# A change to a kernel

A Trainium2 kernel in Tile. Each change is traced through the code before it is run; then its result is given, and at the end why.

## The inputs

From the reference program:

~~~python
D_MODEL = 1024
BATCH = 1
SEQ = 512
DEPTH = 2
A_HEADS = 4
A_HEAD_DIM = 128
D_A = A_HEADS * A_HEAD_DIM
CHUNK = 128
B_GROUPS = 4
D_B = D_MODEL - D_A
B_CONV = 3
D_IN_AB = 2 * D_A + 3 * D_B
D_RNN = D_MODEL
LRU_HEADS = 8
LRU_HEAD_DIM = D_RNN // LRU_HEADS
C_CONV = 4
LRU_C = 8.0
N_GROUPS = 4
EXPERTS_PER_GROUP = 8
N_EXPERTS = N_GROUPS * EXPERTS_PER_GROUP
TOP_K = 2
D_EXPERT = 512
MOE_BLOCK = 128
N_EVEN = (DEPTH + 1) // 2
N_ODD = DEPTH // 2
EPS = 1e-6
kernel_name = "hybrid_gmlp_shortconv_rglru_hmoe"
_drawn_inputs = setup_inputs
def setup_inputs(seed: int = 0) -> dict:
    key = jax.random.key(seed)
    ks = jax.random.split(key, 26)
    def nrm(k, shape, scale):
        return jax.random.normal(k, shape, jnp.float32) * scale
    a8 = jax.random.uniform(ks[17], (N_ODD, D_RNN), jnp.float32, 0.9, 0.999)
    a_base = a8 ** (1.0 / LRU_C)
    c_lambda = jnp.log(a_base) - jnp.log1p(-a_base)
    return {
        "x": nrm(ks[0], (BATCH, SEQ, D_MODEL), 1.0),
        "norm_mix_g": 1.0 + nrm(ks[1], (DEPTH, D_MODEL), 0.05),
        "norm_ffn_g": 1.0 + nrm(ks[2], (DEPTH, D_MODEL), 0.05),
        "norm_final_g": 1.0 + nrm(ks[3], (D_MODEL,), 0.05),
        "ab_w_in": nrm(ks[4], (N_EVEN, D_MODEL, D_IN_AB), D_MODEL ** -0.5),
        "a_ln_g": 1.0 + nrm(ks[5], (N_EVEN, D_A), 0.05),
        "a_ws": nrm(ks[6], (N_EVEN, A_HEADS, CHUNK, CHUNK), CHUNK ** -0.5),
        "a_ws_b": 1.0 + nrm(ks[7], (N_EVEN, A_HEADS, CHUNK), 0.1),
        "b_conv_w": nrm(ks[8], (N_EVEN, B_CONV, D_B), B_CONV ** -0.5),
        "ab_w_out": nrm(ks[9], (N_EVEN, D_A + D_B, D_MODEL), (D_A + D_B) ** -0.5),
        "c_w_in": nrm(ks[10], (N_ODD, D_MODEL, 2 * D_RNN), D_MODEL ** -0.5),
        "c_conv_w": nrm(ks[11], (N_ODD, C_CONV, D_RNN), C_CONV ** -0.5),
        "c_conv_b": nrm(ks[12], (N_ODD, D_RNN), 0.01),
        "c_w_a": nrm(ks[13], (N_ODD, LRU_HEADS, LRU_HEAD_DIM, LRU_HEAD_DIM), LRU_HEAD_DIM ** -0.5),
        "c_b_a": nrm(ks[14], (N_ODD, D_RNN), 0.01),
        "c_w_x": nrm(ks[15], (N_ODD, LRU_HEADS, LRU_HEAD_DIM, LRU_HEAD_DIM), LRU_HEAD_DIM ** -0.5),
        "c_b_x": nrm(ks[16], (N_ODD, D_RNN), 0.01),
        "c_lambda": c_lambda,
        "c_w_out": nrm(ks[18], (N_ODD, D_RNN, D_MODEL), D_RNN ** -0.5),
        "moe_w_rg": nrm(ks[19], (DEPTH, D_MODEL, N_GROUPS), D_MODEL ** -0.5),
        "moe_b_rg": nrm(ks[20], (DEPTH, N_GROUPS), 0.01),
        "moe_w_re": nrm(ks[21], (DEPTH, D_MODEL, N_EXPERTS), D_MODEL ** -0.5),
        "moe_b_re": nrm(ks[22], (DEPTH, N_EXPERTS), 0.01),
        "moe_w_gate": nrm(ks[23], (DEPTH, N_EXPERTS, D_MODEL, D_EXPERT), D_MODEL ** -0.5),
        "moe_w_up": nrm(ks[24], (DEPTH, N_EXPERTS, D_MODEL, D_EXPERT), D_MODEL ** -0.5),
        "moe_w_down": nrm(ks[25], (DEPTH, N_EXPERTS, D_EXPERT, D_MODEL), D_EXPERT ** -0.5),
    }
def setup_inputs(seed=0):
    import zlib
    import numpy as np
    out = dict(_drawn_inputs(seed))
    spreads = {}
    factors = {'c_b_a': 31.624, 'c_b_x': 8.0, 'moe_b_rg': 6.356, 'moe_b_re': 3.293}
    for name, (base, spread) in spreads.items():
        noise = np.random.default_rng([zlib.crc32(name.encode()), seed]).standard_normal(out[name].shape)
        drawn = base * np.exp(spread * noise) if base else spread * noise
        out[name] = __import__('jax').numpy.asarray(drawn.astype(out[name].dtype))
    for name, factor in factors.items():
        out[name] = (out[name] * factor).astype(out[name].dtype)
    return out
~~~

## The kernel

This version passes the check below. Parts that the changes do not touch are left out, as marked.

~~~python
from collections import deque
from contextlib import ExitStack
import concourse.bass as bass
import concourse.tile as tile
from concourse import mybir
from concourse._compat import with_exitstack
F32 = mybir.dt.float32
F32R = mybir.dt.float32r
BF = mybir.dt.bfloat16
I32 = mybir.dt.int32
U32 = mybir.dt.uint32
AF = mybir.ActivationFunctionType
OP = mybir.AluOpType
AX = mybir.AxisListType
ENG = mybir.EngineType
P = 128
T = 512
NT = 4
D = 1024
NJ = 8
NE = 32
CAP = 64
NPAIR = NE // 2
NQ = NPAIR // 2
NOV = 16
NPT = NPAIR + NOV // 2
EPS = 1e-6
RING = 9
AHEAD = 5
BIG = 1.0e6
LOW = -3.0e38
@with_exitstack
def hybrid_trunk(ctx: ExitStack, tc: tile.TileContext, x, norm_mix_g, norm_ffn_g, norm_final_g,
# ... lines 34 to 38 left out
    V, A, G, TE, SY = nc.vector, nc.scalar, nc.gpsimd, nc.tensor, nc.sync
    cons = ctx.enter_context(tc.tile_pool(name="cons", bufs=1))
    ringp = ctx.enter_context(tc.tile_pool(name="ring", bufs=RING))
    big = ctx.enter_context(tc.tile_pool(name="big", bufs=1))
    ps = ctx.enter_context(tc.tile_pool(name="ps", bufs=1, space=bass.MemoryType.PSUM))
    ctx.enter_context(tc.manual_schedule())
    def bank(i, name, shape=(P, 512), dtype=F32):
        return ps.tile(list(shape), dtype, tag=f"b{i}", name=name)
    def f(ap):
        return ap.bitcast(F32)
    stream = []
    def units(kind, u, src, slot="w"):
        n = src.shape[1] * src.shape[2] // 2048
        k = src.shape[1] // n
        for i in range(n):
            stream.append((kind, u, src[:, i * k:(i + 1) * k, :], slot))
    def moe_stream(l):
        slots = ["D1"] + ["w"] * RING + ["D0"]
        n = 0
        for i in range(NPAIR):
            for w, k in ((moe_w_gate, NJ), (moe_w_up, NJ), (moe_w_down, 4)):
                for s in range(2):
                    for e in (2 * i, 2 * i + 1):
                        units("moe", e, w[l, e].rearrange("(p j) f -> p j f", j=k)[:, s * k // 2:(s + 1) * k // 2, :],
                              slots[n % len(slots)])
                        n += 1
    Y0 = (4, 5, 6, 7, 0, 1, 2, 3)
    Y1 = tuple(range(NJ))
    def blocks_of(w):
        return w.rearrange("(j p) f -> p j f", p=P)
# ... lines 69 to 75 left out
    for u in (2, 3, 0, 1):
        units("wi1", u, c_w3[:, :, u * 512:(u + 1) * 512])
        if u == 2:
            stream.append(("wax", 0, [w[0].rearrange("h i j -> i h j") for w in (c_w_a, c_w_x)], "C1"))
    for u in range(2):
        units("wo1", u, c_o3[:, :, u * 512:(u + 1) * 512])
    moe_stream(1)
    ring, aside = deque(), deque()
# ... lines 84 to 86 left out
    def prefetch():
        while pos[0] < stop_at[0] and free[stream[pos[0]][3]]:
            _, _, src, slot = stream[pos[0]]
            pos[0] += 1
            free[slot] -= 1
            pool = ringp if slot == "w" else big
            if isinstance(src, list):
                t = pool.tile([P, len(src), src[0].shape[1], src[0].shape[2]], F32, tag=slot, name="w")
                for i, part in enumerate(src):
                    SY.dma_start(t[:, i], part)
            else:
                t = pool.tile([P, src.shape[1], src.shape[2]], F32, tag=slot, name="w")
                SY.dma_start(t, src)
            if slot == "C1":
                aside.append(t)
            else:
                ring.append((t, slot))
    def take(kind, u):
        while stream[pos[1]][3] == "C1":
            pos[1] += 1
        k, v, _, _ = stream[pos[1]]
        assert (k, v) == (kind, u), (k, v, kind, u)
        pos[1] += 1
        t, slot = ring.popleft()
        used.append(slot)
        return t
    used = deque()
    def done(n=1):
        for _ in range(n):
            free[used.popleft()] += 1
        prefetch()
    bg = deque()
    def later(fn, cost=0.6, must=True):
        bg.append((fn, cost, must))
    def pump(budget):
        while bg and budget > 0:
            fn, cost, _ = bg.popleft()
            fn()
            budget -= cost
    def flush():
        while any(must for _, _, must in bg):
            bg.popleft()[0]()
    def buf(k, shape, name, dtype=F32):
        return big.tile([P, *shape], dtype, tag=f"q{k}", name=name)
    rows0 = cons.tile([NJ, P], F32, name="rows0")
    SY.dma_start(rows0, norm_mix_g[0].rearrange("(m p) -> m p", p=P))
    xin = [big.tile([P, 2, D], F32, tag=f"C{i}", name="xin") for i in range(2)]
# ... lines 134 to 136 left out
    rows = cons.tile([P, P], F32, name="rows")
# ... lines 138 to 149 left out
    ji = big.tile([P, P], I32, tag="t21", name="ji")
    G.iota(ji, pattern=[[1, P]], base=0, channel_multiplier=-1)
    iota = cons.tile([P, 256], F32, name="iota")
    G.iota(iota, pattern=[[1, 256]], base=0, channel_multiplier=0, allow_small_or_imprecise_dtypes=True)
    pidx = cons.tile([P, NPT], F32, name="pidx")
    G.iota(pidx, pattern=[[P, NPT]], base=0, channel_multiplier=1, allow_small_or_imprecise_dtypes=True)
    prow = cons.tile([P, NPT + 1], F32, name="prow")
    G.iota(prow, pattern=[[P, NPT + 1]], base=0, channel_multiplier=0, allow_small_or_imprecise_dtypes=True)
    ident = cons.tile([P, P], F32, name="ident")
    V.tensor_scalar(ident, ji, 0.0, None, op0=OP.is_equal)
    one = cons.tile([P, 1], F32, name="one")
    V.memset(one, 1.0)
    dummy = cons.tile([P, 1], F32, name="dummy")
    def warm(func):
        A.activation(dummy, one, func)
    warm(AF.Sqrt)
    gcol = cons.tile([P, 2, NJ], F32, name="gcol")
    ws = big.tile([P, NT, P], F32, tag="t20", name="ws")
    wr = cons.tile([P, 2, NJ, 36], F32, name="wr")
    upper = cons.tile([P, P], BF, name="upper")
    ones = cons.tile([P, P], BF, name="ones")
    e64 = cons.tile([P, NE], BF, name="e64")
    lim = cons.tile([P, NE], F32, name="lim")
    rank4 = cons.tile([P, 4], F32, name="rank4")
    cols = cons.tile([P, P], F32, name="cols")
    bw = big.tile([P, NT, P], F32, tag="sm1", name="bw")
    wst = big.tile([P, NT, P], F32, tag="sm2", name="wst")
    lc = cons.tile([P, 2, 8], F32, name="lc")
    half = cons.tile([P, 16], F32, name="half")
# ... lines 179 to 190 left out
    def late_constants():
        G.affine_select(ws, ws, pattern=[[0, NT], [-1, P]], compare_op=OP.is_ge, fill=0.0, base=0,
                        channel_multiplier=1)
        V.tensor_scalar(upper, ji, 0.0, None, op0=OP.is_gt)
        V.memset(ones, 1.0)
        V.tensor_scalar(e64, iota[:, 0:NE], float(CAP), ident[:, 0:1], op0=OP.mult, op1=OP.mult)
        V.tensor_scalar(lim, iota[:, 0:NE], float(CAP), float(CAP), op0=OP.mult, op1=OP.add)
        V.tensor_scalar(rank4, iota[:, 0:4], -1.0, 4.0, op0=OP.mult, op1=OP.add)
# ... lines 199 to 214 left out
    def lambda_constants(part):
        if part == 0:
            lam["q"] = big.tile([P, 6, 8], F32, tag="lam", name="q")
        ab, ex, w, w2, acc, lo = (lam["q"][:, k] for k in range(6))
        v = cols[:, 72:80]
        if part == 0:
            V.tensor_scalar(ab, v, -1.0, None, op0=OP.mult)
            V.tensor_tensor(ab, ab, v, op=OP.min)
            A.activation(ex, ab, AF.Exp)
            warm(AF.Silu)
            V.tensor_scalar(half, cols[:, 56:72], 0.5, None, op0=OP.mult)
        elif part == 1:
# ... lines 227 to 233 left out
        else:
            for k in (9, 7, 5, 3):
                V.scalar_tensor_tensor(acc, acc, 1.0 / k, w2, op0=OP.add, op1=OP.mult)
            V.scalar_tensor_tensor(acc, acc, 1.0, w, op0=OP.add, op1=OP.mult)
            V.tensor_scalar(lo, v, 0.0, -2.0, op0=OP.min, op1=OP.mult)
            V.scalar_tensor_tensor(lc[:, 0], acc, 4.0, lo, op0=OP.mult, op1=OP.add)
            V.tensor_scalar(lc[:, 1], lc[:, 0], -2.0, None, op0=OP.mult)
    xT = big.tile([P, NJ, T], F32, tag="xres", name="xT")
    def gain_row(r, b0, tag):
        g = big.tile([P, D], F32, tag=tag, name="gain")
        for s in range(2):
            pg = bank(b0 + s, f"pg{s}")
            for i in range(4):
                TE.matmul(pg[:, i * P:(i + 1) * P],
                          ident[:, r + 4 * s + i:r + 4 * s + i + 1].to_broadcast([P, P]), rows,
                          start=True, stop=True)
            A.copy(g[:, s * 512:(s + 1) * 512], pg)
        return g
    def rstd_of(ss, n=NT):
        ms = big.tile([P, 3, n], F32, tag="ms", name="ms", bufs=4)
        V.tensor_scalar(ms[:, 0], ss, 1.0 / D, EPS, op0=OP.mult, op1=OP.add)
        return rsqrt(ms)
    def rsqrt(ms):
        y, t = ms[:, 2], ms[:, 1]
        A.activation(t, ms[:, 0], AF.Sqrt)
        V.reciprocal(y, t)
        V.tensor_tensor(t, y, y, op=OP.mult)
        V.scalar_tensor_tensor(t, t, -0.5, ms[:, 0], op0=OP.mult, op1=OP.mult)
        V.scalar_tensor_tensor(y, t, 1.5, y, op0=OP.add, op1=OP.mult)
        return y
    def square_sums(o, sq, first, last):
        for c in range(NT):
            TE.matmul(o[:, c:c + 1], sq[:, c * P:(c + 1) * P], one, start=first and c == 0,
                      stop=last and c == NT - 1)
    class Normed:
        def __init__(self, rstd, gains, b):
            self.hh = big.tile([P, NJ, T], F32R, tag="A", name="hh")
            self.hl = big.tile([P, NJ, T], F32R, tag="B", name="hl")
            self.gains = gains
            self.row = bank(b, "prow")
            for c in range(NT):
                TE.transpose(self.row[:, c * P:(c + 1) * P], rstd[:, c:c + 1].to_broadcast([P, P]), ident)
            self.h = {}
        def make(self, j):
            if j < NJ:
                h = self.h[j] = buf(j % 2, (T,), "h")
                V.scalar_tensor_tensor(h, xT[:, j, :], self.gains[:, j:j + 1], self.row, op0=OP.mult, op1=OP.mult)
                A.copy(self.hh[:, j, :], h)
            if j:
                V.tensor_tensor(self.hl[:, j - 1, :], self.h[j - 1], f(self.hh)[:, j - 1, :], op=OP.subtract)
        def begin(self):
            self.make(0)
            self.make(1)
            for j in range(2, NJ + 1):
                later(lambda j=j: self.make(j), 1.9)
    def transposed_input():
        pt = bank(0, "pg0", (P, NJ))
        TE.transpose(pt, rows0, ident[0:NJ, 0:NJ])
        gains = cons.tile([P, NJ], F32, name="gains0")
        V.tensor_copy(gains, pt)
        ss = big.tile([P, NT], F32, tag="ss", name="ss")
        for c in range(NT):
            xc = xin[c // 2][:, c % 2, :]
            for s in range(2):
                pt = bank(1 + (2 * c + s) % 4, "pxt", (P, 4, P))
                for i in range(4):
                    TE.transpose(pt[:, i, :], xc[:, (4 * s + i) * P:(4 * s + i + 1) * P], ident)
                V.tensor_copy(xT[:, 4 * s:4 * s + 4, c * P:(c + 1) * P], pt)
            junk = big.tile([P, D], F32, tag="JK"[c % 2], name="junk")
            A.activation(junk, xc, AF.Square, accum_out=ss[:, c:c + 1])
        return Normed(rstd_of(ss), gains, 5)
    par = [0]
    def split(w, lo):
        par[0] += 1
        shape = [P, *w.shape[1:]]
        wh = big.tile(shape, F32R, tag=f"w{par[0] % 2}", name="wh")
        wl = big.tile(shape, F32R, tag=f"w{par[0] % 2 + 2}", name="wl")
        A.copy(wh, w)
        lo.tensor_tensor(wl, w, f(wh), op=OP.subtract)
        return wh, wl
    first = {}
    def ahead(kind, u, lo=V):
        w = take(kind, u)
        first[kind, u] = w, split(w[:, 0, :], lo)
    def unit(kind, u, b0, step, budget=1.9, begin=lambda: None, lo=V, then=lambda: None):
        o = [bank(b0 + m, f"pu{m}") for m in range(4)]
        if (kind, u) not in first:
            ahead(kind, u, lo)
        w, nxt = first.pop((kind, u))
        begin()
        for j in range(NJ):
            wh, wl = nxt
            if j + 1 < NJ:
                if j % 4 == 3:
                    w = take(kind, u)
                nxt = split(w[:, (j + 1) % 4, :], lo)
            else:
                then()
            if j % 4 == 3:
                done()
            step(o, wh, wl, j, j == 0, j == NJ - 1)
            pump(budget)
        flush()
        return o
    def first_out(kind):
        w = take(kind, 0)
        first[kind, 0] = w, split(w[:, :, 0:P], V)
    def columns_of(n):
        def step(o, wh, wl, j, first, last):
            for i, (a, b) in enumerate(((wh, n.hh), (wh, n.hl), (wl, n.hh))):
                for m in range(4):
                    TE.matmul(o[m], a[:, m * P:(m + 1) * P], b[:, j, :], start=first and i == 0, stop=last and i == 2)
        return step
    def rows_of(n):
        def step(o, wh, wl, j, first, last):
            for i, (a, b) in enumerate(((n.hh, wh), (n.hl, wh), (n.hh, wl))):
                for c in range(NT):
                    TE.matmul(o[c], a[:, j, c * P:(c + 1) * P], b, start=first and i == 0, stop=last and i == 2)
        return step
    class Y:
        def __init__(self):
            self.parts = {}
        def part(self, tag, n, i):
            if tag not in self.parts:
                self.parts[tag] = big.tile([P, n, T], F32R, tag=tag, name="y")
            return self.parts[tag][:, i, :]
        def hi(self, j):
            return self.part(f"C{j // 4}", 4, j % 4)
        def lo(self, j):
            return self.part("D0", 4, j) if j < 4 else self.part("JK"[j // 2 - 2], 2, j % 2)
        def put(self, j, y, lo=V):
            A.copy(self.hi(j), y)
            lo.tensor_tensor(self.lo(j), y, f(self.hi(j)), op=OP.subtract)
    def mixer0():
        n = transposed_input()
        y = Y()
        step = columns_of(n)
        o = unit("wi0", 3, 0, step, 2.0, n.begin, then=lambda: ahead("wi0", 4))
        late_constants()
        gc = [buf(m, (T,), "gc") for m in range(4)]
        z = [buf(4 + m, (T + 2,), "z") for m in range(4)]
        for m in range(4):
            V.memset(z[m][:, 0:2], 0.0)
        for m in range(4):
            later(lambda m=m, o=o: A.copy(gc[m], o[m]), 0.3)
        later(columns, 0.6)
        later(lambda: warm(AF.Gelu_apprx_tanh), 0.1)
        o = unit("wi0", 4, 4, step, then=lambda: ahead("wi0", 1))
        def conv(m, k):
            if k == 0:
                V.tensor_scalar(gc[m], z[m][:, 0:T], cols[:, m:m + 1], None, op0=OP.mult)
            else:
                V.scalar_tensor_tensor(gc[m], z[m][:, k:k + T], cols[:, 4 * k + m:4 * k + m + 1], gc[m],
                                       op0=OP.mult, op1=OP.add)
        for m in range(4):
            later(lambda m=m, o=o: V.tensor_tensor(z[m][:, 2:], o[m], gc[m], op=OP.mult))
        for m in range(4):
            for k in range(3):
                later(lambda m=m, k=k: conv(m, k))
        o = unit("wi0", 1, 0, rows_of(n), 2.4, then=lambda: ahead("wi0", 2))
        vn = [buf(4 + c, (T,), "vn") for c in range(NT)]
        st = big.tile([P, NT, 6], F32, tag="st", name="st")
        mv = big.tile([P, NT, 2], F32, tag="mv", name="mv")
        ms = big.tile([P, 3, NT], F32, tag="ms0", name="ms")
        def vstat(c, o=o):
            A.activation(vn[c], o[c], AF.Gelu_apprx_tanh)
            V.bn_stats(st[:, c, :], vn[c])
            V.bn_aggr(mv[:, c, :], st[:, c, :])
        def vnorm():
            V.tensor_scalar(ms[:, 0], mv[:, :, 1], 1.0, EPS, op0=OP.mult, op1=OP.add)
            r = rsqrt(ms)
            for c in range(NT):
                V.tensor_scalar(vn[c], vn[c], mv[:, c, 0:1], r[:, c:c + 1], op0=OP.subtract, op1=OP.mult)
            warm(AF.Gelu_apprx_tanh)
        for c in range(NT):
            later(lambda c=c: vstat(c), 0.7)
        later(vnorm, 1.9)
        o = unit("wi0", 2, 4, step, then=lambda: ahead("wi0", 0))
        mixed = [buf(4 + m, (T,), "mixed") if m < 0 else None for m in range(4)]
        mx = {}
        def gate_b(m, o=o):
            V.tensor_tensor(gc[m], o[m], gc[m], op=OP.mult)
        def mix(m):
            mx[m] = bank(4 + m, f"mx{m}")
            for c in range(NT):
                TE.matmul(mx[m][:, c * P:(c + 1) * P], vn[c][:, m * P:(m + 1) * P], wst[:, m, :],
                          start=True, stop=True)
        def bias(m):
            mixed[m] = buf(4 + m, (T,), "mixed")
            V.scalar_tensor_tensor(mixed[m].rearrange("p (c t) -> p c t", c=NT),
                                   mx[m].rearrange("p (c t) -> p c t", c=NT), cols[:, 12 + m:13 + m],
                                   bw[:, m:m + 1, :].to_broadcast([P, NT, P]), op0=OP.mult, op1=OP.add)
        for m in range(4):
            later(lambda m=m: gate_b(m))
        for m in range(4):
            later(lambda m=m: mix(m), 0.1)
        for m in range(4):
            later(lambda m=m: bias(m))
        for m in range(4):
            later(lambda m=m: y.put(4 + m, gc[m]))
        o = unit("wi0", 0, 0, step, then=lambda: first_out("wo0"))
        def gated(m, o=o):
            if m < 4:
                ug = buf(2 + m % 2, (T,), "ug")
                A.activation(ug, o[m], AF.Gelu_apprx_tanh)
                V.tensor_tensor(mixed[m], mixed[m], ug, op=OP.mult)
            if m:
                y.put(m - 1, mixed[m - 1])
        for m in range(5):
            later(lambda m=m: gated(m), 1.2)
        return y
    def mixer1(rstd):
        n = Normed(rstd, cols[:, 88:96], 4)
        y = Y()
        step = columns_of(n)
        tags = ("t20", "t21", "sm1", "sm2")
        wax = []
        def recurrence(h0, o):
            hs = range(h0, h0 + 4)
            if h0:
                d1 = big.tile([P, 4, T], F32, tag="D1", name="xc")
                xc = {h: d1[:, h - h0, :] for h in hs}
            else:
                jk = [big.tile([P, 2, T], F32, tag=t, name="xc") for t in "JK"]
                xc = {h: jk[h // 2][:, h % 2, :] for h in hs}
            tr, ti, tt = {}, {}, {}
            def conv(h):
                m = h - h0
                A.activation(xc[h], o[m], AF.Identity, scale=cols[:, 40 + h:41 + h], bias=cols[:, 48 + h:49 + h])
                for k in (2, 1, 0):
                    d = 3 - k
                    V.scalar_tensor_tensor(xc[h][:, d:], o[m][:, :T - d], cols[:, 16 + 8 * k + h:17 + 8 * k + h],
                                           xc[h][:, d:], op0=OP.mult, op1=OP.add)
            def gates(h):
                if not wax:
                    wax.append(aside.popleft())
                for g, th in enumerate((tr, ti)):
                    pg = bank(h0 + (h - h0) // 2 * 2 + g, "pgate")
                    TE.matmul(pg, wax[0][:, g, h, :], xc[h], start=True, stop=True)
                    th[h] = buf(2 * (h - h0) + g, (T,), "th")
                    A.activation(th[h], pg, AF.Tanh, scale=0.5, bias=half[:, 8 * g + h:8 * g + h + 1])
            def decay(h):
                tt[h] = big.tile([P, T], F32, tag=tags[h - h0], name="tt")
                A.activation(tt[h], tr[h], AF.Tanh, scale=lc[:, 0, h:h + 1], bias=lc[:, 0, h:h + 1])
                A.activation(tr[h], tr[h], AF.Exp, scale=lc[:, 1, h:h + 1], bias=lc[:, 1, h:h + 1])
                q = tr[h]
                V.tensor_scalar(q, q, 0.5, 0.5, op0=OP.mult, op1=OP.add)
                V.scalar_tensor_tensor(ti[h], ti[h], 1.0, xc[h], op0=OP.add, op1=OP.mult)
                V.scalar_tensor_tensor(xc[h], tt[h], 1.0, q, op0=OP.add, op1=OP.mult)
                V.scalar_tensor_tensor(q, xc[h], 2.0, q, op0=OP.subtract, op1=OP.mult)
                V.tensor_tensor(ti[h], ti[h], q, op=OP.mult)
                V.tensor_scalar(q, q, -2.0, -1.0, op0=OP.mult, op1=OP.add)
            def roots():
                for h in hs:
                    A.activation(tt[h], tt[h], AF.Sqrt)
                warm(AF.Gelu_apprx_tanh if h0 else AF.Exp)
            def scan(h):
                V.scalar_tensor_tensor(ti[h], ti[h], -1.0, tt[h], op0=OP.mult, op1=OP.mult)
                V.tensor_tensor_scan(xc[h], tr[h], ti[h], 0.0, op0=OP.mult, op1=OP.add)
            return conv, gates, decay, roots, scan, xc
        ug = {}
        def gated(h, o, hs):
            if h in hs:
                ug[h] = buf(2 + h % 2, (T,), "ug")
                A.activation(ug[h], o[h % 4], AF.Gelu_apprx_tanh)
                V.tensor_tensor(ug[h], ug[h], hs[h], op=OP.mult)
            if h - 1 in hs:
                y.put(h - 1, ug[h - 1])
        def queue(*slots):
            for slot in slots:
                for i, t in enumerate(slot):
                    later(lambda t=t: t[0](*t[1:]), 1 if i + 1 == len(slot) else 0)
        o = unit("wi1", 2, 0, step, 2.0, n.begin, then=lambda: ahead("wi1", 3, G))
        c, g, d, roots, s, hs0 = recurrence(0, o)
        queue([(warm, AF.Exp), (c, 0)], [(c, 1)], [(g, 0), (c, 2)], [(g, 1), (d, 0)], [(c, 3)], [(g, 2), (d, 1)],
              [(g, 3), (d, 2)], [(d, 3)])
        o = unit("wi1", 3, 4, step, 1, lo=G, then=lambda: ahead("wi1", 0, G))
        roots0, s0 = roots, s
        c, g, d, roots, s, hs1 = recurrence(4, o)
        queue([(c, 4)], [(c, 5)], [(c, 6), (roots0,)], [(c, 7), (s0, 0)], [(g, 4), (s0, 1)], [(g, 5), (s0, 2)], [(g, 6), (s0, 3)], [(g, 7), (d, 4)])
        o = unit("wi1", 0, 0, step, 1, lo=G, then=lambda: ahead("wi1", 1, G))
        queue([(d, 5)], [(d, 6)], [(d, 7)], [], [(roots,)], [(s, 4), (s, 5)], [(s, 6), (s, 7)])
        queue(*[[(gated, m, o, hs0)] for m in range(5)])
        o = unit("wi1", 1, 4, step, 2, lo=G, then=lambda: first_out("wo1"))
        def freed():
            free["D1"] = 1
            prefetch()
        for m in range(4, 9):
            later(lambda m=m, o=o: gated(m, o, hs1), 1.2)
        later(freed, 0)
        return y
    def project(kind, y, js, b0, moe):
        order = [(0, 0), (1, 0), (0, 1), (1, 1)] + [(m, kh) for m in range(2, NJ) for kh in range(2)]
        ws, o = {}, {}
        def piece(n):
            if n == len(order):
                return None
            m, kh = order[n]
            u = m // 4
            if n == 0:
                w, two = first.pop((kind, 0))
                ws[0] = [w, take(kind, 0)]
                return two
            if u not in ws:
                ws[u] = [take(kind, u) for _ in range(2)]
            w = split(ws[u][kh][:, :, m % 4 * P:(m % 4 + 1) * P], V)
            if (m % 4, kh) == (3, 1):
                done(2)
            return w
        nxt = piece(0)
        for n, (m, kh) in enumerate(order):
            wh, wl = nxt
            nxt = piece(n + 1)
            if not kh:
                o[m] = bank(b0 + m % 2, "po")
            for i, (w, part) in enumerate(((wh, y.hi), (wh, y.lo), (wl, y.hi))):
                for kk in range(4):
                    TE.matmul(o[m], w[:, kk, :], part(js[4 * kh + kk]), start=kh + i + kk == 0,
                              stop=(kh, i, kk) == (1, 2, 3))
                if moe and (m, kh, i) == (NJ - 1, 1, 0):
                    moe.sums()
            if n == 0:
                pump(3.5)
            if n == 1:
                pump(1e9)
                if moe:
                    warm(AF.Sqrt)
            if kh:
                V.tensor_tensor(xT[:, m, :], o[m], xT[:, m, :], op=OP.add)
                if m == 0:
                    continue
            if moe and (m > 1 and not kh or (m, kh) == (1, 1)):
                moe.block(m - 1)
        if moe:
            moe.block(NJ - 1)
    class Moe:
        def __init__(self, l, b0):
            self.l = l
            self.b0 = b0
            s1 = big.tile([P, 512], F32, tag="sm1", name="s1")
            self.s2 = big.tile([P, 512], F32, tag="sm2", name="s2")
            self.rt = [big.tile([P, 512], F32, tag=f"t2{k}", name="rt") for k in range(2)]
            self.used = [0, 0]
            self.e12 = s1[:, 0:256].rearrange("p (k c e) -> p k c e", k=2, c=NT)
            self.own = s1[:, 256:384].rearrange("p (c e) -> p c e", c=NT)
            self.eb = big.tile([P, NT, NE], BF, tag="eb", name="eb")
            self.brow = self.sm(36)
            misc = bank(b0 + 2, "misc", (P, 512))
            pb = misc[:, 400:436]
            TE.matmul(pb, ident[:, 124 + l:125 + l].to_broadcast([P, P]), rows[:, 0:36], start=True, stop=True)
            V.tensor_copy(self.brow, pb)
            self.pl = misc[:, 0:144].rearrange("p (c e) -> p c e", c=NT)
            self.ss = misc[:, 144:148]
            self.pr = bank((b0 + 6) % 8, "prank", (P, NT + 1, NE))
            self.sq = None
            self.xh = self.xl = None
            self.st = {}
            self.xt = {}
        def sm(self, *shape):
            n = 1
            for d in shape:
                n *= d
            k = 0 if self.used[0] + n <= 512 else 1
            t = self.rt[k][:, self.used[k]:self.used[k] + n]
            self.used[k] += n
            assert self.used[k] <= 512
            if len(shape) == 1:
                return t
            names = "abcd"[:len(shape)]
            return t.rearrange(f"p ({' '.join(names)}) -> p {' '.join(names)}",
                               **{k: d for k, d in zip(names, shape)})
        def block(self, m):
            sq = buf(m % 2, (T,), "sq")
            A.activation(sq, xT[:, m, :], AF.Square)
            for c in range(NT):
                TE.matmul(self.pl[:, c, :], xT[:, m, c * P:(c + 1) * P], wr[:, self.l, m, :],
                          start=(m == 0 and c == 0), stop=False)
            if m == 0:
                self.acc = big.tile([P, T], F32, tag="t1b", name="acc")
                self.sq = sq
                self.xh = big.tile([P, NT, NJ, P], F32R, tag="A", name="xh")
                self.xl = big.tile([P, NT, NJ, P], F32R, tag="B", name="xl")
            elif m < NJ - 1:
                G.tensor_tensor(self.acc, self.sq if m == 1 else self.acc, sq, op=OP.add)
            else:
                square_sums(self.ss, sq, False, True)
            pt = bank(self.b0 + 3, "ptr")
            for c in range(NT):
                TE.transpose(pt[:, c * P:(c + 1) * P], xT[:, m, c * P:(c + 1) * P], ident)
            def rows_of_block(t):
                return t[:, :, :, 16 * m:16 * m + 16].rearrange("t c j q -> t c q j")
            pt4 = pt.rearrange("t (c q j) -> t c q j", c=NT, j=NJ)
            def parts():
                A.copy(rows_of_block(self.xh), pt4)
                V.tensor_tensor(rows_of_block(self.xl), pt4, rows_of_block(f(self.xh)), op=OP.subtract)
            if m < NJ - 1:
                parts()
            else:
                self.last_parts = parts
        def sums(self):
            square_sums(self.ss, self.acc, False, False)
        def choose(self):
            sm = self.sm
            lg, gm = sm(NT, 36), sm(NT)
            self.rstd = rstd_of(self.ss)
            V.tensor_tensor(lg, self.pl, self.rstd.unsqueeze(2).to_broadcast([P, NT, 36]), op=OP.mult)
            V.tensor_tensor(lg, lg, self.brow[:, None, :].to_broadcast([P, NT, 36]), op=OP.add)
            l3 = lg[:, :, 32:36]
            V.tensor_reduce(gm, l3, op=OP.max, axis=AX.X)
            eq, mx = sm(NT, 4), sm(NT)
            V.tensor_tensor(eq, l3, gm.unsqueeze(2).to_broadcast([P, NT, 4]), op=OP.is_equal)
            V.tensor_tensor(eq, eq, rank4[:, None, :].to_broadcast([P, NT, 4]), op=OP.mult)
            V.tensor_reduce(mx, eq, op=OP.max, axis=AX.X)
            V.tensor_tensor(eq, eq, mx.unsqueeze(2).to_broadcast([P, NT, 4]), op=OP.is_lt)
            for c in range(NT):
                V.scalar_tensor_tensor(self.own[:, c].rearrange("p (g e) -> p g e", g=4),
                                       eq[:, c].unsqueeze(2).to_broadcast([P, 4, 8]), LOW,
                                       lg[:, c, 0:32].rearrange("p (g e) -> p g e", g=4), op0=OP.mult, op1=OP.add)
            v8 = sm(NT, 8)
            ix = big.tile([P, NT, 8], U32, tag="ix", name="ix")
            for c in range(NT):
                V.max(v8[:, c], self.own[:, c])
            for c in range(NT):
                V.max_index(ix[:, c], v8[:, c], self.own[:, c])
            for k in range(2):
                V.tensor_tensor(self.e12[:, k], iota[:, None, 0:NE].to_broadcast([P, NT, NE]),
                                ix[:, :, k:k + 1].to_broadcast([P, NT, NE]), op=OP.is_equal)
            V.tensor_tensor(self.eb, self.e12[:, 0], self.e12[:, 1], op=OP.add)
            for c in range(NT):
                pr = self.pr[:, c, :]
                TE.matmul(pr, ones, e64, start=True, stop=False)
                for cc in range(c):
                    TE.matmul(pr, ones, self.eb[:, cc, :], start=False, stop=False)
                TE.matmul(pr, upper, self.eb[:, c, :], start=False, stop=True)
            self.last_parts()
            top = sm(2, NT)
            for k in range(2):
                V.tensor_scalar(top[:, k], ix[:, :, k], float(CAP), float(CAP), op0=OP.mult, op1=OP.add)
            pk = self.s2[:, 0:256].rearrange("p (k c e) -> p k c e", k=2, c=NT)
            for k in range(2):
                V.tensor_tensor(pk[:, k], self.e12[:, k], self.pr[:, 0:NT], op=OP.mult)
            self.slot, self.over = sm(2, NT), sm(2, NT)
            sl = sm(2, NT)
            V.tensor_reduce(sl, pk, op=OP.add, axis=AX.X)
            V.tensor_tensor(self.over, sl, top, op=OP.is_ge)
            V.scalar_tensor_tensor(self.slot, self.over, BIG, sl, op0=OP.mult, op1=OP.add)
            self.lg, self.gm, self.v8 = lg, gm, v8
        def spread(self, q, c):
            if c == 0:
                self.st[q] = []
                self.at = self.slot
                if q:
                    self.at = big.tile([P, 2, NT], F32, tag="sq", name="at", bufs=2)
                    V.tensor_scalar(self.at, self.slot, -256.0 * q, None, op0=OP.add)
            if c % 2 == 0:
                self.st[q].append(buf(2 * (q % 2) + c // 2, (2, 256), "st", F32R))
            st = self.st[q][c // 2][:, c % 2]
            tmp = big.tile([P, 256], F32, tag="t1a", name="tmp", bufs=2)
            if c == NT - 1 and q == 0:
                tm2 = big.tile([P, 256], F32, tag="t1b", name="tm2")
                G.tensor_scalar(tmp, iota[:, 0:256], self.at[:, 0, c:c + 1], None, op0=OP.is_equal)
                G.tensor_scalar(tm2, iota[:, 0:256], self.at[:, 1, c:c + 1], None, op0=OP.is_equal)
                G.tensor_tensor(st, tmp, tm2, op=OP.add)
            else:
                V.tensor_scalar(tmp, iota[:, 0:256], self.at[:, 0, c:c + 1], None, op0=OP.is_equal)
                V.scalar_tensor_tensor(st, iota[:, 0:256], self.at[:, 1, c:c + 1], tmp, op0=OP.is_equal, op1=OP.add)
        def gather(self, q, j, n=256, st=None):
            if j == 0:
                self.xt[q] = big.tile([P, NJ, n], F32, tag=f"C{q % 2}" if q < NQ else "J", name="xt")
            st = st or (lambda c: self.st[q][c // 2][:, c % 2])
            px = bank((5, 4)[j % 2] if q == 0 else 5, "px", (P, n))
            for c in range(NT):
                TE.matmul(px, self.xh[:, c, j, :], st(c), start=(c == 0), stop=False)
                TE.matmul(px, self.xl[:, c, j, :], st(c), start=False, stop=(c == NT - 1))
            g = gcol[:, self.l, j:j + 1]
            if j % 2 or q == 0:
                A.activation(self.xt[q][:, j, :], px, AF.Copy, scale=g)
            else:
                V.tensor_scalar(self.xt[q][:, j, :], px, g, None, op0=OP.mult)
        def gates(self):
            sm, pr, l3 = self.sm, self.pr, self.lg[:, :, 32:36]
            for cc in range(NT):
                TE.matmul(pr[:, NT, :], ones, self.eb[:, cc, :], start=(cc == 0), stop=(cc == NT - 1))
            ex, d21 = sm(NT, 4), sm(NT)
            V.tensor_tensor(ex, l3, self.gm.unsqueeze(2).to_broadcast([P, NT, 4]), op=OP.subtract)
            V.tensor_tensor(d21, self.v8[:, :, 1], self.v8[:, :, 0], op=OP.subtract)
            A.activation(ex, ex, AF.Exp)
            A.activation(d21, d21, AF.Exp)
            warm(AF.Silu)
            cnt, nb, ends, adj, one32 = sm(NE), sm(NE), sm(NE), sm(NE), sm(NE)
            V.tensor_copy(cnt, pr[:, NT, :])
# ... lines 725 to 757 left out
            self.gp = big.tile([P, 2, 2 * NT, NPT], F32, tag="t1b", name="gp")
# ... lines 759 to 761 left out
            self.po = big.tile([P, 2 * NT, P], F32, tag="J", name="po")
# ... lines 763 to 765 left out
        def extras(self):
            sm, ends = self.sm, self.ends
            self.obf = big.tile([P, NOV], F32, tag="obf", name="obf")
# ... lines 769 to 779 left out
            self.cnt_i = big.tile([1, 1], I32, tag="cnt_i", name="cnt_i")
            V.tensor_copy(self.cnt_i, nit[0:1, 0:1])
        def by_slot(self):
            pgs = bank(6, "pgs", (P, 2, NPT))
            for i in range(2 * NT):
                TE.matmul(pgs, self.po[:, i], self.gp[:, :, i, :], start=(i == 0), stop=(i == 2 * NT - 1))
            self.gs = big.tile([P, 2, NPT], F32, tag="gs", name="gs")
            V.tensor_copy(self.gs, pgs)
        def slot_rows(self):
            self.sr = big.tile([P, 2, T], F32, tag="K", name="sr")
            for k in range(2):
                pb = bank(6 + k, f"psr{k}")
                for c in range(NT):
                    TE.transpose(pb[:, c * P:(c + 1) * P], self.slots[:, k, c:c + 1].to_broadcast([P, P]), ident)
                A.copy(self.sr[:, k], pb)
        def place(self, col):
            sp = big.tile([P, T], F32R, tag="w0", name="sp")
            tmp = big.tile([P, T], F32, tag="t1b", name="tmp")
            V.tensor_scalar(tmp, self.sr[:, 0], col, None, op0=OP.is_equal)
            V.scalar_tensor_tensor(sp, self.sr[:, 1], col, tmp, op0=OP.is_equal, op1=OP.add)
            return sp
        def combine(self, sp, yh, yl, after=None):
            def step(i):
                pc = bank(6 + i % 2, f"pc{i % 2}")
                if self.l:
# ... lines 805 to 813 left out
                if after:
                    after(i, self)
            return [lambda i=i: step(i) for i in range(NJ)]
        def token_rows(self):
            self.rows = big.tile([P, NT, D], F32, tag="xres", name="rows1")
            for c in range(NT):
                G.tensor_tensor(self.rows[:, c, :].rearrange("t (p j) -> t j p", j=NJ), f(self.xh)[:, c],
                                f(self.xl)[:, c], op=OP.add)
        def two(self, o, xt, w, j, first, last, wide):
            for s in range(2):
                TE.matmul(o[64 * s:64 * s + 64, :], xt[:, 64 * s:64 * s + 64], w[s][:, j, wide],
                          start=first, stop=last)
        def experts(self, xt, by, weights, done, between, during=lambda k, j: None, n=4):
            pg, pu = bank(0, "pg"), bank(1, "pu")
            for k, o in enumerate((pg, pu)):
# ... lines 829 to 835 left out
                if k == 0:
                    between(0)
                    sg = big.tile([P, 512], F32, tag="w1", name="sg")
                    A.activation(sg, pg, AF.Silu, scale=by(1))
            hid = big.tile([P, 512], F32, tag="w2", name="hid")
# ... lines 841 to 845 left out
            hT = big.tile([P, 4, P], F32, tag="w3", name="hT")
# ... lines 847 to 859 left out
            between(3)
            yh = [buf(4 + s, (512,), "yh", F32R) for s in range(2)]
            yl = [buf(6 + s, (512,), "yl", F32R) for s in range(2)]
            for s in range(2):
                A.activation(yh[s], pd[s], AF.Copy, scale=by(0))
                V.scalar_tensor_tensor(yl[s], pd[s], by(0), f(yh[s]), op0=OP.mult, op1=OP.subtract)
            return yh, yl
        def blocks(self, after):
# ... lines 868 to 874 left out
                def during(k, j):
                    if p == 0 and k == 0:
                        for i in ((0, 1) if j == 0 else (j + 1,) if j < NJ - 1 else ()):
                            self.gather(0, i)
                    if steps and 8 * k + j >= 2 and j % 2 == 0:
                        steps.pop(0)()
# ... lines 881 to 922 left out
            prefetch()
            warm(AF.Sqrt)
            for t in steps:
                t()
        def overflow(self, n_over):
            slot = big.tile([P, 2, NT], F32, tag="sq", name="slot", bufs=2)
            by = big.tile([P, 2, NOV // 2], F32, tag="go", name="by")
            col = big.tile([P, 1], F32, tag="ocol", name="col")
# ... lines 931 to 933 left out
            nxt = big.tile([P, NOV], F32, tag="nxt", name="nxt")
            eid = big.tile([1, 2], I32, tag="eid", name="eid")
            with tc.For_i(0, n_over, 1):
                V.tensor_copy(eid, self.obf[0:1, 0:2])
                ids = [nc.values_load(eid[0:1, s:s + 1], engines=[ENG.SP], min_val=0, max_val=NE - 1,
                                      skip_runtime_bounds_check_because="a count of 32 comparisons, at most 31")
                       for s in range(2)]
                so = [buf(i, (2, P), "so", F32R) for i in range(2)]
                for c in range(NT):
                    tmp = big.tile([P, P], F32, tag="t1a", name="tmp", bufs=2)
# ... lines 944 to 948 left out
                def loaded(k, part):
                    src, n = ((moe_w_gate, NJ), (moe_w_up, NJ), (moe_w_down, 4))[k]
                    j, h = (part, 0) if k < 2 else divmod(part, 2)
                    w = []
                    for s in range(2):
                        w.append(big.tile([P, 1, 512], F32, tag=f"sm{s + 1}", name="wo"))
                        e = src[self.l][bass.ds(ids[s], 1)].rearrange("o (p j) f -> p (o j) f", j=n)
                        SY.dma_start(w[s], e[:, j:j + 1, 512 * h:512 * h + 512])
                    return w
# ... lines 958 to 966 left out
    def moe_after(kind, y, js, l, b0, after, stop_here):
        if stop_here:
            return project(kind, y, js, b0, None)
        m = Moe(l, b0)
        warm(AF.Sqrt)
        project(kind, y, js, b0, m)
        free["D0"] = free["D1"] = 1
        prefetch()
        m.choose()
        warm(AF.Exp)
        for c in range(NT):
            m.spread(0, c)
        m.gates()
        if l:
            m.token_rows()
        m.blocks(after)
        return m
    def store():
        o = out[0].rearrange("(c p) d -> p c d", p=P)
        for j in range(NJ):
            pt = bank(j % 8, "pst", (P, NT, P))
            for c in range(NT):
                TE.transpose(pt[:, c, :], xT[:, j, c * P:(c + 1) * P], ident)
            r = buf(j, (NT, P), "r")
            V.tensor_copy(r, pt)
            SY.dma_start(o[:, :, j * P:(j + 1) * P], r)
    class Sums:
        def __init__(self, b):
            self.o = bank(b, "pss", (P, NT))
            self.sq = {}
        def __call__(self, i):
            self.sq[i] = buf(i % 4, (T,), "sq")
            A.activation(self.sq[i], xT[:, i, :], AF.Square)
            if i in (1, 3, 5):
                G.tensor_tensor(self.sq[i], self.sq[i], self.sq[i - 1], op=OP.add)
            if i in (3, 5):
                square_sums(self.o, self.sq[i - 2], i == 3, False)
            if i == 7:
                for k in (5, 6, 7):
                    square_sums(self.o, self.sq[k], False, k == 7)
    y = mixer0()
    late = []
    def sums(i, m):
        if not late:
            late.append(Sums(5))
        late[0](i)
# ... lines 1013 to 1016 left out
    if stop == "m1":
        moe_after("wo1", y, Y1, 1, 0, None, True)
        return store()
    o = out[0].rearrange("(c p) d -> p c d", p=P)
    fin = {}
    def finish(i, m):
        c, s = divmod(i, 2)
        if not fin:
            fin["ss"] = big.tile([P, NT, 2], F32, tag="ss", name="ss")
        ss = fin["ss"]
        h = slice(s * 512, (s + 1) * 512)
        A.activation(buf(s, (T,), "junk"), m.rows[:, c, h], AF.Square, accum_out=ss[:, c, s:s + 1])
        for k in {3: [0], 5: [1], 7: [2, 3]}.get(i, []):
            ms = big.tile([P, 3, 1], F32, tag="ms", name="ms", bufs=4)
# ... lines 1031 to 1033 left out
            r = big.tile([P, D], F32, tag=("A", "B", "D0", "D1")[k], name="r")
# ... lines 1035 to 1039 left out
            SY.dma_start(o[:, k, :], r)
    m = moe_after("wo1", y, Y1, 1, 0, finish if stop is None else None, False)
    if stop == "e1":
        for c in range(NT):
            SY.dma_start(o[:, c, :], m.rows[:, c, :])
_INS = ['x', 'norm_mix_g', 'norm_ffn_g', 'norm_final_g',
# ... lines 1046 to 1048 left out
_OUTS = [((1, 512, 1024), 'float32')]
def kernel(**inputs):
# ... lines 1051 to 1057 left out
    for name in _INS:
        a = _np.ascontiguousarray(inputs[name])
        arrays[f"in_{name}_dram"] = a
        args.append(nc.dram_tensor(f"in_{name}_dram", a.shape, _mybir.dt.from_np(a.dtype), kind="ExternalInput").ap())
    for i, (shape, dtype) in enumerate(_OUTS):
        dt = _mybir.dt.from_np(_np.dtype(dtype))
        args.append(nc.dram_tensor(f"out_{i}_dram", shape, dt, kind="ExternalOutput").ap())
# ... lines 1065 to 1070 left out
~~~

## The check

Each version is built for the chip and then run in the instruction-level simulator with its race detector on. The run must end, and the outputs must be finite and agree with the reference within bounds. A version can fail by a data race, a semaphore race, a deadlock, NaN or inf, wrong values, a read of memory that it has not written, or a refusal by the build. The simulator fills memory that was never written with NaN and refuses most reads of bytes that still belong to an earlier tile. Tile gives a tile its slot at its first write; tiles of one tag take their slots in the order in which the code first writes them, while other ready work may be reordered; a deadlock over slots is found when the kernel is built. The race detector takes semaphore waits and drains, with what follows from them, as order. Queue order serves between TensorE's matmuls and transposes, except in the row-tile case below; on another engine it does not order a compute instruction's write after an earlier compute instruction's read, whatever the distance. It also counts as data races, when nothing orders them, two engines on one PSUM bank and 32-partition quadrant, reads included; two matmuls from different row tiles of one tiling mode into one bank and quadrant; and two Pool instructions in which different Q7 cores both read or both write the same 16 partitions, the cores being counted from each operand's start partition. A wait on an engine's compute instruction covers its earlier compute instructions. Most reads of SBUF or PSUM bytes last written under another tensor's name are refused, padding included.

## Change 1, to the kernel above

~~~diff
--- before.py
+++ after.py
@@ -480,6 +480,8 @@
                 V.tensor_scalar(q, q, 0.5, 0.5, op0=OP.mult, op1=OP.add)
                 V.scalar_tensor_tensor(ti[h], ti[h], 1.0, xc[h], op0=OP.add, op1=OP.mult)
                 V.scalar_tensor_tensor(xc[h], tt[h], 1.0, q, op0=OP.add, op1=OP.mult)
+            def newton(h):
+                q = tr[h]
                 V.scalar_tensor_tensor(q, xc[h], 2.0, q, op0=OP.subtract, op1=OP.mult)
                 V.tensor_tensor(ti[h], ti[h], q, op=OP.mult)
                 V.tensor_scalar(q, q, -2.0, -1.0, op0=OP.mult, op1=OP.add)
@@ -490,31 +492,31 @@
             def scan(h):
                 V.scalar_tensor_tensor(ti[h], ti[h], -1.0, tt[h], op0=OP.mult, op1=OP.mult)
                 V.tensor_tensor_scan(xc[h], tr[h], ti[h], 0.0, op0=OP.mult, op1=OP.add)
-            return conv, gates, decay, roots, scan, xc
+            return conv, gates, decay, newton, roots, scan, xc
         ug = {}
-        def gated(h, o, hs):
+        def gated(h, o, hs, lo=V):
             if h in hs:
                 ug[h] = buf(2 + h % 2, (T,), "ug")
                 A.activation(ug[h], o[h % 4], AF.Gelu_apprx_tanh)
                 V.tensor_tensor(ug[h], ug[h], hs[h], op=OP.mult)
             if h - 1 in hs:
-                y.put(h - 1, ug[h - 1])
+                y.put(h - 1, ug[h - 1], lo)
         def queue(*slots):
             for slot in slots:
                 for i, t in enumerate(slot):
                     later(lambda t=t: t[0](*t[1:]), 1 if i + 1 == len(slot) else 0)
         o = unit("wi1", 2, 0, step, 2.0, n.begin, then=lambda: ahead("wi1", 3, G))
-        c, g, d, roots, s, hs0 = recurrence(0, o)
-        queue([(warm, AF.Exp), (c, 0)], [(c, 1)], [(g, 0), (c, 2)], [(g, 1), (d, 0)], [(c, 3)], [(g, 2), (d, 1)],
-              [(g, 3), (d, 2)], [(d, 3)])
+        c, g, d, w, roots, s, hs0 = recurrence(0, o)
+        queue([(warm, AF.Exp), (c, 0)], [(c, 1)], [(g, 0), (c, 2)], [(g, 1), (d, 0), (w, 0)], [(c, 3)], [(g, 2), (d, 1), (w, 1)],
+              [(g, 3), (d, 2), (w, 2)], [(d, 3), (w, 3)])
         o = unit("wi1", 3, 4, step, 1, lo=G, then=lambda: ahead("wi1", 0, G))
         roots0, s0 = roots, s
-        c, g, d, roots, s, hs1 = recurrence(4, o)
-        queue([(c, 4)], [(c, 5)], [(c, 6), (roots0,)], [(c, 7), (s0, 0)], [(g, 4), (s0, 1)], [(g, 5), (s0, 2)], [(g, 6), (s0, 3)], [(g, 7), (d, 4)])
+        c, g, d, w, roots, s, hs1 = recurrence(4, o)
+        queue([(c, 4)], [(c, 5)], [(c, 6), (roots0,)], [(c, 7), (s0, 0)], [(g, 4), (s0, 1)], [(g, 5), (s0, 2)], [(g, 6), (s0, 3), (d, 4)], [(g, 7), (d, 5)])
         o = unit("wi1", 0, 0, step, 1, lo=G, then=lambda: ahead("wi1", 1, G))
-        queue([(d, 5)], [(d, 6)], [(d, 7)], [], [(roots,)], [(s, 4), (s, 5)], [(s, 6), (s, 7)])
-        queue(*[[(gated, m, o, hs0)] for m in range(5)])
-        o = unit("wi1", 1, 4, step, 2, lo=G, then=lambda: first_out("wo1"))
+        e = lambda m, lo=V: (gated, m, o, hs0, lo)
+        queue([(d, 6)], [(d, 7)], [(roots,)], [e(0), (w, 4)], [e(1),(w, 5), (s, 4)], [e(2),(w, 6), (s, 5)], [e(3),(w, 7), (s, 6)], [e(4), (s, 7)])
+        o = unit("wi1", 1, 4, step, 1, lo=G, then=lambda: first_out("wo1"))
         def freed():
             free["D1"] = 1
             prefetch()
~~~

### Trace

**Step 1. Hunks.**
- Hunk 1 cuts `decay(h)` after its third Vector instruction. The remaining three (`q`, `ti[h]`, `q` again) become `newton(h)`, with `q = tr[h]`. It touches tags `q{2*(h-h0)}`, `q{2*(h-h0)+1}` and `xc`.
- Hunk 2a returns six functions and `xc`. `gated` gains `lo=V`, passed to `y.put`.
- Hunk 2b: the first queue adds `(w, 0)`..`(w, 3)`, each directly after its `(d, h)`.
- Hunk 2c: the second queue moves `(d, 4)` to slot 7 and `(d, 5)` to slot 8.
- Hunk 2d: the third queue interleaves `e(0)`..`e(4)` with `(w, 4..7)` and `(s, 4..7)`. It touches the `ug` tags q2 and q3, and PSUM banks 0-3 by read.
- Hunk 2e: the budget of unit `("wi1", 1)` goes from 2 to 1.

**Step 2. The split of decay.** Is anything used in `newton` undefined there or changed between the halves? `decay` leaves `q = tr[h]` holding 0.5·exp+0.5, `ti[h]` holding (ti+1)·xc, and `xc[h]` holding (tt+1)·q. `newton` names `tr`, `ti` and `xc`, all closed over from `recurrence`. For h = 4..7, `roots` now comes between. placeholder The reader of the unrooted `tt`, `V.scalar_tensor_tensor(xc[h], tt[h], 1.0, q, ...)`, stays in `decay`, before `roots`. The arithmetic is unchanged. Operands remain fp32 SBUF tiles on the Vector engine.

**Step 3. Unpacking and the lambda.** The return order `conv, gates, decay, newton, roots, scan, xc` matches `c, g, d, w, roots, s, hs0`. The name `w` in `mixer1` collides with nothing in its printed body. `e = lambda m, lo=V: (gated, m, o, hs0, lo)` is called while `queue(...)` evaluates its arguments, so `o` is the result of unit 0, on banks 0-3, and `hs0` is the first half's dictionary. The tuple is unpacked as `t[0](*t[1:])`, which fits `gated(h, o, hs, lo=V)`. The parameter `lo` always stays V. This closes.

**Step 4. First queue.** For h = 0, `(g, 0)` precedes `(d, 0)`, then `(w, 0)`. For h = 3, `(g, 3)` precedes `(d, 3)`, `(w, 3)`. The same instructions run in the same order per head as before. `queue` gives all but the last entry in a slot cost 0, so the pairs count as one unit of budget. It closes at `flush()`, which empties the rest before the next queue.

**Step 5. Second queue, slot reuse.** Does the second half's `th` take q tags too early? `gates(4)` first writes q0 and q1. Their old holders `tr[0]`, `ti[0]` are last read in `(s0, 0)`, one slot before `(g, 4)`. `gates(5)` writes q2 and q3; `(s0, 1)` is in the preceding slot. `gates(7)` writes q6 and q7, after `(s0, 3)`. `(d, 4)` writes `tt[4]` under tag t20, last read by `(s0, 0)`. `(d, 5)` writes t21, last read by `(s0, 1)`. `(g, 4)` and `(g, 5)` have given `tr` and `ti` by then. This queue closes.

**Step 6. Third queue, roots and scans.** `(d, 6)`, `(d, 7)` precede `(roots,)`, which covers `hs` = 4..7; `tt[4]` and `tt[5]` come from the earlier queue. Each scan has its Newton step before it: `(w, 4)` precedes `(s, 4)` by a slot, and `(w, 7)` precedes `(s, 7)` by one. Values are sound if the tiles survive until then. Whether they survive is the next question.

**Step 7. Third queue, tags q2 and q3.** Which tiles hold q2 and q3 when `e(0)` runs? For h0 = 4, `th[h] = buf(2 * (h - h0) + g, (T,), "th")` gives `tr[4]` q0, `ti[4]` q1, `tr[5]` q2, `ti[5]` q3, `tr[6]` q4, and so on to `ti[7]` q7. `gated(0)` does `ug[h] = buf(2 + h % 2, (T,), "ug")`, which is q2. `big` has `bufs=1`, and `buf` passes no other count, so q2 has one slot.

The written order from slot 4 is `e(0)`, `(w, 4)`; `e(1)`, `(w, 5)`, `(s, 4)`; `e(2)`, `(w, 6)`, `(s, 5)`; `e(3)`, `(w, 7)`, `(s, 6)`; `e(4)`, `(s, 7)`. `pump` and `flush` both take from the left of one deque, so budgets move the calls against matmuls but do not permute them.

At `e(0)`, `A.activation(ug[h], o[h % 4], AF.Gelu_apprx_tanh)` is the first write of `ug[0]`. It needs the slot of `tr[5]`. That tile is still needed by `(w, 5)`, which reads and writes `q = tr[5]`, and by `(s, 5)`, whose `V.tensor_tensor_scan(xc[h], tr[h], ti[h], ...)` is its last reader. Both come later. Before the change `(s, 5)` preceded every `gated`.

**Step 8. Following the wait.** The next Vector instruction of `e(0)` is `V.tensor_tensor(ug[h], ug[h], hs[h], op=OP.mult)`, which waits for the gelu on the Scalar engine. The gelu waits for the release of `tr[5]`. That release waits for `(w, 5)` and `(s, 5)`, all on the Vector engine and behind the multiply. The Trainium skill's PSUM page states that the Scalar and Vector queues are strict FIFO, so those instructions cannot overtake the multiply on the engine. The cycle is: gelu of `ug[0]` → release of q2 → `(s, 5)` → Vector queue → multiply of `ug[0]` → gelu.

Could a different order break it? Data alone would let `(w, 5)` go first, since it does not read `ug`. But `ctx.enter_context(tc.manual_schedule())` is in force and the code is laid out as a hand-made order, so a rescue by reordering is not to be expected.

**Step 9. The same fault again.** `e(1)` takes q3, held by `ti[5]`, last read by the first instruction of `(s, 5)`, one slot after `e(1)`. `ug[2]` on q2 follows, `(s, 5)` still not issued. The middle trip has the same conflict. Only `e(3)` comes after `(s, 5)`.

**Step 10. Remaining places.** `e(m)` reads banks 0-3, while unit `("wi1", 1)` accumulates in 4-7, so no new PSUM bank pairing is seen. `xc` of heads 0..3 lies in J and K; `y.lo(4)` and above reuse those tags only through `gated(5..8, hs1)`, after `e(3)`. `hi(4)` takes C1, formerly `wax`, last read in `(g, 7)`. The budget 1 leaves the rest of the queue to `flush()`. None adds a fault.

**Step 11. Weighing.** The only finding is the early claim on q2, then q3, while head 5's gate tiles are live. With one slot, a tile gets its slot only once the earlier one is released, so the expected form is a cyclic wait over slots found during the build, rather than an overwritten value or a refused read. Forecast: a deadlock at the first write of `ug[0]`.

Verdict before the run: it deadlocks (chance of passing: 4 in 100).

### Result

The version deadlocked.

~~~text
DeadlockException: Deadlock detected!
Tile w_5777 (needed by I-5778, InstDMACopy from kernel.py::99) is waiting for a slot of tag 'D1' of pool 'big' (bufs=1); all of that tag's slots are held by xc_5313.
Tile ug_5604 (needed by I-5605, InstActivation from kernel.py::500) is waiting for a slot of tag 'q2' of pool 'big' (bufs=1); all of that tag's slots are held by th_5449.
If the tiles on a line above must be live at the same time, raise bufs= for their tag or give some of them another tag.
  line 1067, in kernel: with _tile.TileContext(nc) as tc:
~~~

## Trying a fix

Steps 7 to 9 found this: `ug_5604` waits for `q2`, held by `th_5449`, which is `tr[5]`; `w_5777` waiting for `D1` behind `xc_5313` follows from it. The repair puts `ug` on q0 and q1, and `(s, 4)`, their last user, before `e(0)`.

~~~diff
--- before.py
+++ after.py
@@ -497,5 +497,5 @@
         def gated(h, o, hs, lo=V):
             if h in hs:
-                ug[h] = buf(2 + h % 2, (T,), "ug")
+                ug[h] = buf(h % 2, (T,), "ug")
                 A.activation(ug[h], o[h % 4], AF.Gelu_apprx_tanh)
                 V.tensor_tensor(ug[h], ug[h], hs[h], op=OP.mult)
@@ -516,5 +516,5 @@
         o = unit("wi1", 0, 0, step, 1, lo=G, then=lambda: ahead("wi1", 1, G))
         e = lambda m, lo=V: (gated, m, o, hs0, lo)
-        queue([(d, 6)], [(d, 7)], [(roots,)], [e(0), (w, 4)], [e(1),(w, 5), (s, 4)], [e(2),(w, 6), (s, 5)], [e(3),(w, 7), (s, 6)], [e(4), (s, 7)])
+        queue([(d, 6)], [(d, 7)], [(roots,)], [(w, 4), (s, 4), e(0)], [e(1), (w, 5)], [e(2), (w, 6), (s, 5)], [e(3), (w, 7), (s, 6)], [e(4), (s, 7)])
         o = unit("wi1", 1, 4, step, 1, lo=G, then=lambda: first_out("wo1"))
         def freed():
~~~

Head 4's gates leave q0 and q1 at `(s, 4)`, before either is claimed. Each later `ug[h]` takes the slot of `ug[h - 2]`, whose last reader stands in an earlier `gated`. No tag grows. The new risk is `sq` in `Moe.block`, also on q0 and q1; its first call follows `pump(1e9)`, so the last `ug` is already consumed. A second fault hidden by the deadlock remains possible but is not visible. Chance of passing: 91 in 100.

The patched version passed the check.

The run confirms that moving `ug` to q0 and q1, with `(w, 4)` and `(s, 4)` ahead of `e(0)`, builds and agrees with the reference; the patched version was not run on a chip. It does not test either edit alone. The patch cures the fault. It gives up queueing `e(0)` ahead of head 4's Newton step and scan, and `e(1)` and `(w, 5)` ahead of that scan; the rest of the interleaving stays. The printed lines show no other place to mend.

## Why change 1 failed

The deciding rule is the slot rule in the section on the check: a tile gets its slot at its first write, so with one slot the earlier holder's last use must be able to finish first. The Trainium skill's PSUM page states that the Scalar and Vector queues are FIFO.

The kernel before the change had the same q2 and q3 claims, but its queue placed every `(s, 4)`..`(s, 7)` before the first `gated`.

On a chip. The build stops while the instructions are being ordered, so no program exists and nothing reaches a chip.

The trace in hindsight. The forecast was right. Steps 7 and 8 decided it, naming the tag, the holder and the waiting gelu.

Step 9 is false in "last read by the first instruction of `(s, 5)`": the second, `V.tensor_tensor_scan(xc[h], tr[h], ti[h], ...)`, also reads `ti[5]`. Its "Only `e(3)` comes after `(s, 5)`" omits `e(4)`, which follows too but claims no `ug`.

Step 10 is false in "The budget 1 leaves the rest of the queue to `flush()`": eight slots of cost 1 meet eight pumps of budget 1, so none is left. Step 4's "empties the rest" errs in the same way: the first queue also has eight slots for eight pumps of budget 1, so `flush()` finds nothing.

Step 8's view that `manual_schedule()` allows no rescue was a guess; the failing build showed none. The q3 conflict of step 9 is not in the message, and in the patched version `mixer1` makes no `ug` claim on q3. The D1 wait was not foreseen; it went away with the q2 wait, without an edit to any D1 line.

To carry over. When queued work is interleaved with earlier-finished work, list for each tag the last use of the tile whose slot the next tile takes, and check that it can finish without anything that waits for the next tile's first write. Queueing that use before the write is the plain way. Look closest where the writer's own follow-up shares an in-order engine with that last use.
